# A change to a kernel

A Trainium2 kernel in Tile. Each change is traced through the code before it is run; then its result is given, and at the end why.

## The inputs

From the reference program:

~~~python
D_MODEL = 1024
BATCH = 1
SEQ = 512
DEPTH = 2
HEAD_DIM = 64
A_HEADS = 8
A_KV_HEADS = 2
B_GROUPS = ((128, 1), (512, 4), (2048, 16))
B_HEADS_PER_GROUP = 4
B_HEADS = len(B_GROUPS) * B_HEADS_PER_GROUP
GRID_W = 64
ROPE_THETA = 10000.0
Q_BLOCK = 128
N_EXPERTS = 16
N_GROUPS = 4
EXPERTS_PER_GROUP = N_EXPERTS // N_GROUPS
TOP_K = 2
D_EXPERT = 256
LN_EPS = 1e-5
RMS_EPS = 1e-6
DN_ALPHA = (2.0 * DEPTH) ** 0.25
DN_BETA = (8.0 * DEPTH) ** -0.25
A_Q = A_HEADS * HEAD_DIM
A_KV = A_KV_HEADS * HEAD_DIM
B_W = B_HEADS * HEAD_DIM
B_OUT = B_HEADS_PER_GROUP * HEAD_DIM
N_IN = A_Q + 2 * A_KV + 3 * B_W + 2 * D_MODEL
IN_SPLITS = (A_Q, A_Q + A_KV, A_Q + 2 * A_KV, A_Q + 2 * A_KV + B_W,
             A_Q + 2 * A_KV + 2 * B_W, A_Q + 2 * A_KV + 3 * B_W)
kernel_name = "hybrid_gqa_dilated_moe_encoder"
_drawn_inputs = setup_inputs
def setup_inputs(seed: int = 0) -> dict:
    key = jax.random.key(seed)
    ks = jax.random.split(key, 24)
    f32 = jnp.float32
    n = lambda k, shape, sc: jax.random.normal(k, shape, f32) * sc
    d = D_MODEL
    return {
        "x": n(ks[0], (BATCH, SEQ, d), 1.0),
        "c": n(ks[1], (BATCH, d), 1.0),
        "w_ada": n(ks[2], (DEPTH, d, 6 * d), 0.5 * d ** -0.5),
        "b_ada": n(ks[3], (DEPTH, 6 * d), 0.02),
        "w_in": n(ks[4], (DEPTH, d, N_IN), d ** -0.5),
        "q_norm_g": 1.0 + n(ks[5], (DEPTH, HEAD_DIM), 0.02),
        "k_norm_g": 1.0 + n(ks[6], (DEPTH, HEAD_DIM), 0.02),
        "w_branch_a": n(ks[7], (DEPTH, A_Q, d), A_Q ** -0.5),
        "w_branch_b": n(ks[8], (DEPTH, B_OUT, d), B_OUT ** -0.5),
        "w_out": n(ks[9], (DEPTH, d, d), DN_BETA * d ** -0.5),
        "ln1_g": 1.0 + n(ks[10], (DEPTH, d), 0.02),
        "ln1_b": n(ks[11], (DEPTH, d), 0.02),
        "w_router": n(ks[12], (d, N_EXPERTS), d ** -0.5),
        "router_bias": n(ks[13], (N_EXPERTS,), 0.01),
        "w_exp_gate": n(ks[14], (DEPTH, N_EXPERTS, d, D_EXPERT), d ** -0.5),
        "w_exp_up": n(ks[15], (DEPTH, N_EXPERTS, d, D_EXPERT), d ** -0.5),
        "w_exp_down": n(ks[16], (DEPTH, N_EXPERTS, D_EXPERT, d), DN_BETA * D_EXPERT ** -0.5),
        "ln2_g": 1.0 + n(ks[17], (DEPTH, d), 0.02),
        "ln2_b": n(ks[18], (DEPTH, d), 0.02),
    }
def setup_inputs(seed=0):
    import zlib
    import numpy as np
    out = dict(_drawn_inputs(seed))
    spreads = {}
    factors = {'b_ada': 4.042, 'q_norm_g': 25.739, 'k_norm_g': 25.245, 'router_bias': 3.338}
    for name, (base, spread) in spreads.items():
        noise = np.random.default_rng([zlib.crc32(name.encode()), seed]).standard_normal(out[name].shape)
        drawn = base * np.exp(spread * noise) if base else spread * noise
        out[name] = __import__('jax').numpy.asarray(drawn.astype(out[name].dtype))
    for name, factor in factors.items():
        out[name] = (out[name] * factor).astype(out[name].dtype)
    return out
~~~

## The kernel

This version passes the check below. Parts that the changes do not touch are left out, as marked.

~~~python
from contextlib import ExitStack
import numpy as np
import concourse.bass as bass
import concourse.tile as tile
from concourse import mybir
F32 = mybir.dt.float32
F32R = mybir.dt.float32r
BF16 = mybir.dt.bfloat16
I32 = mybir.dt.int32
AF = mybir.ActivationFunctionType
OP = mybir.AluOpType
X = mybir.AxisListType.X
PSUM = bass.MemoryType.PSUM
DRAM = bass.MemoryType.DRAM
P = 128
S = 512
D = 1024
NT = S // P
DEPTH = 2
HD = 64
NE = 16
NG = 4
CAP = 128
LIM = CAP
ALPHA = float((2.0 * DEPTH) ** 0.25)
# ... lines 26 to 30 left out
def constants():
    parts = []
    off = [0]
    def add(name, a):
# ... lines 35 to 41 left out
    row = np.repeat(np.arange(S // 64), 64).astype(np.float32)
    col = np.tile(np.arange(64), S // 64).astype(np.float32)
# ... lines 44 to 61 left out
    add("tp1", np.tile(np.arange(1, NT + 1), (P, 1)))
    add("iota", np.tile(p, (P, 1)))
    add("low", np.tile(np.tril(np.ones((4, 4)), -1).reshape(1, 16), (P, 1)))
    sel = np.zeros((P, 2, P))
# ... lines 66 to 70 left out
def build(tc, A, out, dbg=None):
    nc = tc.nc
    dbg = dbg or {}
    with ExitStack() as es:
        pool = lambda **k: es.enter_context(tc.tile_pool(**k))
        cst = pool(name="cst", bufs=1)
        wp = pool(name="wp", bufs=2)
        fp = pool(name="fp", bufs=NF4)
        rp = pool(name="rp", bufs=NROW)
        ep = pool(name="ep", bufs=NE8)
        sp = pool(name="sp", bufs=5)
        sm = pool(name="sm", bufs=4)
        ps = pool(name="ps", bufs=1, space=PSUM)
        dr = pool(name="dr", bufs=1, space=DRAM)
        V, ACT, PE, PO, SY = nc.vector, nc.scalar, nc.tensor, nc.gpsimd, nc.sync
        def f4(name, shape, dt=F32):
            return fp.tile([P] + list(shape), dt, tag="f4", name=name)
        def e8(name, shape, dt=F32):
            return ep.tile([P] + list(shape), dt, tag="e8", name=name)
        def sc(name, shape, dt=F32, p=P):
            return sp.tile([p] + list(shape), dt, tag="sc", name=name)
        def small(name, shape, dt=F32, bufs=4, p=P):
            return sm.tile([p] + list(shape), dt, tag=name, name=name, bufs=bufs)
        def pmm(shape, name="mm"):
            return ps.tile(shape, F32, tag="mm", name=name, bufs=2)
        def ptp(shape, name="tp", dt=F32):
            return ps.tile(shape, dt, tag="tp", name=name, bufs=2)
        def pat(shape, name="at"):
            return ps.tile(shape, F32, tag="at", name=name, bufs=4)
        def tcols(t):
            return slice(t * P, (t + 1) * P)
# ... lines 102 to 106 left out
        SY.dma_start(craw, A["c"].rearrange("o (k p) -> p (o k)", p=P))
        ACT.activation(cond, craw, AF.Sigmoid)
        V.tensor_mul(cond, cond, craw)
        xt = []
        for t in range(NT):
            z = f4(f"x{t}", [D])
            SY.dma_start(z, A["x"][0][tcols(t), :])
            xt.append(z)
        csrc = A["consts"]
# ... lines 116 to 127 left out
        PO.dma_start(trib, csrc[:, _COLS["tri"][0]:_COLS["tri"][0] + P])
        oneb = cst.tile([P, P], BF16, name="oneb")
        V.memset(oneb, 1.0)
        low = ct["low"].rearrange("p (i j) -> p i j", i=4)[:, None]
        selr = cst.tile([P, 2, P], F32R, name="selr")
        mhalf = ct["mhalf"]
        selc = sc("selc", [2, P])
        ACT.dma_start(selc, csrc[:, _COLS["sel"][0]:_COLS["sel"][0] + 2 * P].rearrange("p (a b) -> p a b", a=2))
        V.tensor_copy(selr, selc)
        iotab = cst.tile([P, P], BF16, name="iotab")
        PO.dma_start(iotab, csrc[:, _COLS["iota"][0]:_COLS["iota"][0] + P])
        brows = sc("brows", [P])
        ACT.dma_start(brows[0:96, :], A["b_ada"].rearrange("l (c n) -> (l c) n", n=P))
        bcol = cst.tile([P, 96], F32, name="bcol")
        pb = ptp([P, 96])
# ... lines 143 to 149 stand in the diff
        mcol = {(l, k): cst.tile([P, 8], F32, name=f"mc{l}_{k}") for l in range(DEPTH) for k in range(6)}
# ... lines 151 to 161 stand in the diff
            if big:
                h = a // 2
                Hb = e8("wHb", shape, F32R)
                Lb = e8("wLb", shape, F32R)
            for i in range(a // h):
                s = slice(i * h, (i + 1) * h)
                if big:
                    H, L = Hb[:, s], Lb[:, s]
                else:
                    H = wp.tile([P, h] + shape[1:], F32R, tag="wH", name="wH", bufs=NWH)
                    L = wp.tile([P, h] + shape[1:], F32R, tag="wL", name="wL", bufs=NWH)
# ... lines 173 to 180 stand in the diff
            n = len(ks)
            for i, k in enumerate(ks):
                lH, lL = lf(k)
                rH, rL = rf(k)
                PE.matmul(o, lhsT=lH, rhs=rH, start=(i == 0), stop=False)
                PE.matmul(o, lhsT=lH, rhs=rL, start=False, stop=False)
                PE.matmul(o, lhsT=lL, rhs=rH, start=False, stop=(i == n - 1))
        def row_load(src):
            r = rp.tile([P, D], F32, tag="row", name="row")
            ACT.dma_start(r, src.to_broadcast([P, D]))
            return r
        def ada_raw(l, c, h, m, tag="raw"):
            if tag == "e8":
                raw = e8("eraw", [m, 512])
            else:
                raw = wp.tile([P, m, 512], F32, tag="raw", name="araw", bufs=NRAW)
            SY.dma_start(raw, A["w_ada"][l, h * m * P:(h + 1) * m * P, c * 512:(c + 1) * 512]
                         .rearrange("(k p) n -> p k n", p=P))
            return raw
        def ada_mac(acc, raw, k0, m, first, skip=0):
            for k in range(skip, m):
                ck = cond[:, k0 + k:k0 + k + 1]
                if first and k == skip:
                    last = V.tensor_scalar(acc, raw[:, k, :], ck, None, op0=OP.mult)
                else:
                    last = V.scalar_tensor_tensor(acc, raw[:, k, :], ck, acc, op0=OP.mult, op1=OP.add)
            return last
        def ada_acc(l, c):
            acc = sp.tile([P, 512], F32, tag="acc", name="acc", bufs=2)
# ... lines 210 to 239 left out
        def parts(src, lo, hi):
# ... lines 241 to 243 left out
            for i in range(2):
                a, b = max(lo, 512 * i), min(hi, 512 * i + 512)
                if a < b:
                    r.append((src[i][:, a - 512 * i:b - 512 * i], slice(a, b)))
            return r
        def stats(src):
            st = small("st", [2, 6])
            for i in range(2):
                V.bn_stats(st[:, i, :], parts(src, i * 512, (i + 1) * 512)[0][0])
            mv = small("mv", [2])
            V.bn_aggr(mv, st.rearrange("p a b -> p (a b)"))
            r = pool_rsqrt("rstd", mv[:, 1:2], LN_EPS, 1.0, 1)
            nb = small("nb", [1])
            PO.tensor_scalar(nb, mv[:, 0:1], r, -1.0, op0=OP.mult, op1=OP.mult)
            return mv[:, 0:1], r, nb
        issued = {}
        def norm(src, name, g, b, st=None, cut=None):
            cut = cut or CUT
            m, r, nb = st or stats(src)
            n = f4(name, [D])
            for p, z in parts(src, cut, D):
                issued["act"] = ACT.activation(n[:, z], p, AF.Identity, bias=nb, scale=r)
            for p, z in parts(src, 0, cut):
                V.scalar_tensor_tensor(n[:, z], p, m, g[:, z], op0=OP.subtract, op1=OP.mult)
            a, z = slice(0, cut), slice(cut, D)
            issued["dve"] = V.scalar_tensor_tensor(n[:, a], n[:, a], r, b[:, a], op0=OP.mult, op1=OP.add)
            if cut < D:
                PO.tensor_tensor(n[:, z], n[:, z], g[:, z], op=OP.mult)
                PO.tensor_tensor(n[:, z], n[:, z], b[:, z], op=OP.add)
            return n
        def plain(src, dst, st=None):
            m, r, nb = st or stats(src)
            ACT.activation(dst, src, AF.Identity, bias=nb, scale=r)
        def transposes(src, dst, n, w=P):
            for i in range(n):
# ... lines 279 to 285 stand in the diff
            zT = [f4(f"zT{i}", [2, S]) for i in range(4)]
            for t in range(NT):
                plain(xt[t], xt[t])
                for q in range(2):
                    p = ptp([P, 4, P])
                    transposes(lambda i: xt[t][:, (4 * q + i) * P:(4 * q + i + 1) * P], p, 4)
                    for j in range(2):
                        (ACT.copy if j else V.tensor_copy)(zT[2 * q + j][:, :, tcols(t)], p[:, 2 * j:2 * j + 2, :])
            tags = ["raw"] * 4 + ["e8"] * 4
            prev = None
            for c in (2, 3, 0, 1):
                raw = ada_raw(0, c, 0, 4, tags.pop(0))
                part = ada_cols(lambda k: raw[:, k], lambda k: cond[:, k:k + 1], NPE)
                acc = sp.tile([P, 512], F32, tag="acc", name="acc", bufs=2)
                ada_mac(acc, raw, 0, 4, True, skip=NPE)
                i = ada_mac(acc, ada_raw(0, c, 1, 4, tags.pop(0)), 4, 4, False)
                if prev:
                    with tc.issue_after(i.ins):
                        ada_col(0, *prev)
                prev = c, acc, part
            hH = [f4(f"hH{i}", [2, S], F32R) for i in range(4)]
            hL = [f4(f"hL{i}", [2, S], F32R) for i in range(4)]
            def apply(k):
                z, H, L = (u[k // 2][:, k % 2, :] for u in (zT, hH, hL))
                i = V.tensor_scalar(z, z, mcol[0, 1][:, k:k + 1], mcol[0, 0][:, k:k + 1], op0=OP.mult, op1=OP.add)
                ACT.copy(H, z)
                (PO if k % 2 else V).tensor_tensor(L, z, H.bitcast(F32), op=OP.subtract)
                return i
            W = w_block(0, 0)
            for k in range(4):
                i = apply(k)
            with tc.issue_after(i.ins):
# ... lines 318 to 320 left out
            return hH, hL, W
        def head_next(l):
            hH = [f4(f"hH{i}", [2, S], F32R) for i in range(4)]
            hL = [f4(f"hL{i}", [2, S], F32R) for i in range(4)]
            def tile_in(t, x, st):
                z = f4("hn", [D])
                plain(x, z, st)
                F = f4("hF", [8, P])
                for q in range(2):
# ... lines 330 to 335 left out
                    for j in range(2 * q, 2 * q + 2):
                        f, H, L = F[:, 2 * j:2 * j + 2, :], hH[j][:, :, tcols(t)], hL[j][:, :, tcols(t)]
# ... lines 338 to 340 left out
        def layer(l, hH, hL, W0, after=None):
# ... lines 342 to 369 left out
            for b in range(3):
                W = wblk(256 * b) if b else W0
# ... lines 372 to 393 left out
            def fill_b():
                for g in range(3):
                    qkb = e8("qkB", [4, S])
                    for which, lst in ((0, qB), (1, kB)):
                        W = wblk(768 + 768 * which + 256 * g)
# ... lines 399 to 407 left out
                    W = wblk(2304 + 256 * g)
# ... lines 409 to 426 left out
            def fill_g():
                for j in range(4):
                    dst = e8("gate", [4, S])
                    for b in range(2):
                        W = wblk(3072 + 512 * j + 256 * b)
# ... lines 432 to 448 left out
            def rope(t):
                src = qk[t]
# ... lines 451 to 515 left out
                    AV[h] = [rp.tile([P, 2, S], F32, tag="row", name=f"pT{i}") for i in range(2)]
# ... lines 517 to 552 left out
                bt = rp.tile([P, w], F32, tag="row", name="biasB")
# ... lines 554 to 630 left out
            rows = [rp.tile([P, 2, S], F32, tag="row", name=f"st{i}")[0:4] for i in range(2)]
# ... lines 632 to 661 left out
            wrow = [rp.tile([P, 2, S], F32R, tag="row", name=f"wr{i}")[0:8] for i in range(2)]
# ... lines 663 to 679 left out
            wb = A["w_branch_b"][l]
            bH = f4("bH", [2, S], F32R)
            bL = f4("bL", [2, S], F32R)
            def join():
                for i in range(2):
                    for g in range(3):
                        p = pat([P, S], "fb")
                        PE.matmul(p, lhsT=selr[0:8, i, :], rhs=wrow[g], start=True, stop=True)
                        V.tensor_mul(oB[g][:, i, :], oB[g][:, i, :], p)
                    PO.tensor_tensor(oB[0][:, i, :], oB[0][:, i, :], oB[1][:, i, :], op=OP.add)
                    V.tensor_add(oB[0][:, i, :], oB[0][:, i, :], oB[2][:, i, :])
                    dump(f"bT{l}", oB[0][:, i, :], lambda a: a[i * P:(i + 1) * P])
                    ACT.copy(bH[:, i, :], oB[0][:, i, :])
                    V.tensor_sub(bL[:, i, :], oB[0][:, i, :], bH[:, i, :].bitcast(F32))
            for b in range(2):
                if b == 1:
                    join()
                WA = wsplit(wa[:, 512 * b:512 * b + 512].rearrange("(k p) n -> p k n", p=P), [4, 512])
                for c in range(4):
                    p = pmm([P, S])
                    gemm3(p, range(4), lambda k: WA(k, slice(c * P, (c + 1) * P)),
                          lambda k: (aH[k // 2][:, k % 2, :], aL[k // 2][:, k % 2, :]))
                    V.tensor_mul(gates[b][:, c, :], p, gates[b][:, c, :])
            mH = [f4(f"mH{i}", [2, S], F32R) for i in range(4)]
            mL = [f4(f"mL{i}", [2, S], F32R) for i in range(4)]
            for b in range(2):
                WB = wsplit(wb[:, 512 * b:512 * b + 512].rearrange("(k p) n -> p k n", p=P), [2, 512])
                for c in range(4):
                    ch = 4 * b + c
                    p = pmm([P, S])
                    gemm3(p, range(2), lambda k: WB(k, slice(c * P, (c + 1) * P)), lambda k: (bH[:, k, :], bL[:, k, :]))
                    ga, gb = gates[b][:, c, :], gates[2 + b][:, c, :]
                    V.tensor_mul(gb, p, gb)
                    (PO if c % 2 else V).tensor_tensor(ga, ga, gb, op=OP.add)
                    dump(f"mT{l}", ga, lambda a: a[ch * P:(ch + 1) * P])
# ... lines 715 to 720 stand in the diff
            xr = []
            for t in range(NT):
                z = f4(f"xr{t}", [D])
                ACT.dma_start(z, (A["x"][0] if l == 0 else xdr)[tcols(t), :])
                ACT.mul(z, z, ALPHA)
                xr.append(z)
            WO = [wsplit(A["w_out"][l][:, 256 * b:256 * b + 256].rearrange("(k p) n -> p k n", p=P), [8, 256], big=(b >= 2))
                  for b in range(4)]
# ... lines 729 to 734 stand in the diff
                cb = slice(256 * b, 256 * b + 256)
                p = pmm([P, 256])
                gemm3(p, range(8), lambda k: (mH[k // 2][:, k % 2, tcols(t)], mL[k // 2][:, k % 2, tcols(t)]),
                      lambda k: WO[b](k, slice(0, 256)))
                y = sc("mix", [256])
                V.tensor_mul(y, p, r_g1[:, cb])
                PO.tensor_tensor(xr[t][:, cb], xr[t][:, cb], y, op=OP.add)
            for t in range(NT):
                out_block(t, 0)
            for t in range(NT):
                for b in range(1, 4):
                    out_block(t, b)
# ... lines 747 to 769 stand in the diff
            g4 = lambda z: z.rearrange("p t (g e) -> p (t g) e", g=NG)
            cmp = sc("cmp", [2, NTG, 4, 4])
            def ranks(v, n, dst):
                d, e = cmp[:, 0, 0:n], cmp[:, 1, 0:n]
                V.tensor_tensor(d, v[:, :, None, :].to_broadcast([P, n, 4, 4]), v[:, :, :, None].to_broadcast([P, n, 4, 4]),
                                op=OP.subtract)
                V.scalar_tensor_tensor(e, d, 0.0, low.to_broadcast([P, n, 4, 4]), op0=OP.is_equal, op1=OP.mult)
                V.scalar_tensor_tensor(d, d, 0.0, e, op0=OP.is_gt, op1=OP.add)
                V.reduce_sum(dst, d, axis=X)
            rank = rt("rank", [NTG, 4])
            ranks(g4(sel), NTG, rank)
            top = rt("top", [NTG, 4])
            V.scalar_tensor_tensor(top, rank, 2.0, g4(sel), op0=OP.is_lt, op1=OP.mult)
            gs = rt("gs", [NT, NG])
            V.reduce_sum(gs.rearrange("p t g -> p (t g)"), top, axis=X)
            gr = rt("gr", [NT, NG])
            ranks(gs, NT, gr)
            V.scalar_tensor_tensor(rank, gr.rearrange("p t g -> p (t g)")[:, :, None].to_broadcast([P, NTG, 4]), 8.0, rank,
                                   op0=OP.mult, op1=OP.add)
            te = lambda z: z.rearrange("p (t g) e -> p t (g e)", t=NT)
            asgb = small("asgb", [NT, NE], BF16, bufs=1)
            V.tensor_scalar(asgb, te(rank), 2.0, None, op0=OP.is_lt)
            o1, o2 = rt("o1", [NTG, 4]), rt("o2", [NTG, 4])
            for k, o in enumerate((o1, o2)):
                V.tensor_scalar(o, rank, float(k), None, op0=OP.is_equal)
            pos = pat([P, NT + 1, NE], "pos")
            for t in range(NT):
                for u in range(t):
                    PE.matmul(pos[:, t, :], lhsT=oneb, rhs=asgb[:, u, :], start=(u == 0), stop=False)
                PE.matmul(pos[:, t, :], lhsT=trib, rhs=asgb[:, t, :], start=(t == 0), stop=True)
            for u in range(NT):
                PE.matmul(pos[:, NT, :], lhsT=oneb, rhs=asgb[:, u, :], start=(u == 0), stop=(u == NT - 1))
            posf = rt("posf", [NT + 1, NE])
            V.tensor_copy(posf, pos)
            tmp = rt("tmp", [NT, NE])
# ... lines 805 to 808 left out
            src = small("src", [2, NT, 2, NE], BF16, bufs=1)
# ... lines 810 to 820 left out
            row = rt("row", [NE])
# ... lines 822 to 826 left out
            order1 = V.tensor_scalar(tidx, vidx, 1, None, op0=OP.logical_shift_right)
            for k, o in enumerate((o1, o2)):
                V.tensor_mul(tmp, te(o), sco)
                V.reduce_sum(sv[:, k, 1, :], tmp, axis=X)
            den = rt("den", [NT])
            V.tensor_add(den, sv[:, 0, 1, :], sv[:, 1, 1, :])
            V.reciprocal(den, den)
            gt = rt("gt", [2, NT])
            V.tensor_mul(gt, sv[:, :, 1, :], den[:, None, :].to_broadcast([P, 2, NT]))
            gm = rt("gm", [2, NT])
            V.tensor_scalar(gm, sv[:, :, 0, :], float(LIM), None, op0=OP.is_lt)
            V.tensor_mul(gm, gm, gt)
            go = rt("go", [2, NT])
            V.tensor_sub(go, gt, gm)
            cnt = rt("cnt", [1])
            V.reduce_max(cnt, posf[:, NT, :], axis=X)
            cnti = small("cnti", [1], I32, bufs=1)
            V.tensor_copy(cnti, cnt)
            r_g2 = row_load(moddr[l, 5])
            y_ins, YE = [], []
            XE, XS, WD = {}, {}, {}
            def x_load(e):
                xe = f4("xe", [D])
                PO.memset(xe, 0.0)
                PO.indirect_dma_start(
                    out=xe, out_offset=None, in_=h2d,
                    in_offset=bass.IndirectOffsetOnAxis(ap=tidx[:, e:e + 1], axis=0),
                    bounds_check=S - 1, oob_is_err=False)
                XE[e] = xe
            def x_split(e):
                xe = XE.pop(e)
                xH = f4("xH", [8, P], F32R)
                xL = f4("xL", [8, P], F32R)
                for q in range(2):
                    p = ptp([P, 4, P])
                    transposes(lambda i: xe[:, (4 * q + i) * P:(4 * q + i + 1) * P], p, 4)
                    split_ps(p, xH[:, 4 * q:4 * q + 4, :], xL[:, 4 * q:4 * q + 4, :])
# ... lines 864 to 885 stand in the diff
                p = ptp([P, 2, P])
# ... lines 887 to 903 stand in the diff
                for o in y_ins:
                    tc.declare_no_dep(st.ins, o.ins, reason="rows are distinct")
                y_ins.append(st)
            G = f4("G", [NKEEP, NT, P])
            def keep_weights():
                for i in range(NKEEP):
                    e = NE - NKEEP + i
                    we = rt("we", [2, NT])
                    for k, o in enumerate((o1, o2)):
                        V.tensor_mul(we[:, k], te(o)[:, :, e], gm[:, k])
                        V.tensor_sub(gm[:, k], gm[:, k], we[:, k])
                    V.tensor_add(we[:, 0], we[:, 0], we[:, 1])
                    a = sc("ae", [NT, P])
                    p = ptp([P, NT, P])
                    for t in range(NT):
# ... lines 919 to 924 stand in the diff
            for e in range(NE):
                if e + AHEAD < NE:
# ... lines 927 to 932 stand in the diff
                x_up(e)
                if e + 1 < NE:
                    x_split(e + 1)
            ys = []
            for t in range(NT):
                for k in range(2):
# ... lines 939 to 999 stand in the diff
            W0 = w_block(l + 1, 0) if nxt else None
            Y, XO = {}, {}
            def combine(t):
                y = [pat([P, 512], "y") for _ in range(2)]
                for j in range(2):
                    js = slice(512 * j, 512 * j + 512)
                    PE.matmul(y[j], lhsT=ident, rhs=x1[t][:, js], start=True, stop=False)
                    for i in range(NKEEP):
                        PE.matmul(y[j], lhsT=G[:, i, t, :], rhs=YE[i][:, js], start=False, stop=(i == NKEEP - 1))
                Y[t] = y, stats(y)
            def finish(t):
                y, st = Y.pop(t)
                n = norm(y, "xo", r_g, r_b, st, CUT2)
                SY.dma_start((xdr if nxt else out[0])[tcols(t), :], n)
                XO[t] = n, nxt and stats(n)
            for i in range(NT + 2):
                if i < NT:
                    combine(i)
                if 1 <= i <= NT:
                    finish(i - 1)
                if nxt and i >= 2:
                    nxt[2](i - 2, *XO.pop(i - 2))
            return nxt and (*nxt[:2], W0, issued["dve"])
        h = head_first(xt)
        for l in range(DEPTH):
            h = layer(l, *h)
# ... lines 1026 to 1036 stand in the diff
CUT = 896
NPE = 1
CUT2 = 1024
ADA = ((4, 5, 8, 9, 6, 7, 10, 11, 14, 15, 12, 13, 16, 17), (8, 9, 6, 7, 10, 11))
NWH = 6
_INS = ["x", "c", "w_ada", "b_ada", "w_in", "q_norm_g", "k_norm_g", "w_branch_a", "w_branch_b", "w_out",
        "ln1_g", "ln1_b", "w_router", "router_bias", "w_exp_gate", "w_exp_up", "w_exp_down", "ln2_g", "ln2_b"]
def kernel(**inputs):
    import concourse.bacc as bacc
    from concourse.bass_utils import run_bass_kernel_spmd
    nc = bacc.Bacc("TRN2", target_bir_lowering=False, num_devices=1)
    arrays, A = {}, {}
    for name in _INS:
        a = np.ascontiguousarray(inputs[name])
        arrays[f"in_{name}"] = a
        A[name] = nc.dram_tensor(f"in_{name}", a.shape, mybir.dt.from_np(a.dtype), kind="ExternalInput").ap()
    a = constants()
    arrays["in_consts"] = a
    A["consts"] = nc.dram_tensor("in_consts", a.shape, F32, kind="ExternalInput").ap()
    out = nc.dram_tensor("out_0", (1, S, D), F32, kind="ExternalOutput").ap()
    with tile.TileContext(nc) as tc:
        build(tc, A, out)
    r = run_bass_kernel_spmd(nc, [arrays], core_ids=[0])
    return r.results[0]["out_0"]
~~~

## The check

Each version is built for the chip and then run in the instruction-level simulator with its race detector on. The run must end, and the outputs must be finite and agree with the reference within bounds. A version can fail by a data race, a semaphore race, a deadlock, NaN or inf, wrong values, a read of memory that it has not written, or a refusal by the build. The simulator fills memory that was never written with NaN and refuses most reads of bytes that still belong to an earlier tile. Tile gives a tile its slot at its first write; tiles of one tag take their slots in the order in which the code first writes them, while other ready work may be reordered; a deadlock over slots is found when the kernel is built.

## Change 1, to the kernel above

~~~diff
--- before.py
+++ after.py
@@ -143,7 +143,6 @@
         PE.transpose(pb, brows[0:96, :], ident[0:96, 0:96])
         V.tensor_copy(bcol, pb)
         wrt = cst.tile([P, 8, NE], F32, name="wrt")
-        ACT.dma_start(wrt, A["w_router"].rearrange("(k p) e -> p k e", p=P))
         rbias = cst.tile([P, NE], F32, name="rbias")
         ACT.dma_start(rbias, A["router_bias"][None, :].to_broadcast([P, NE]))
         y2 = dr.tile([2 * S, D], F32, name="y2")
@@ -151,11 +150,17 @@
         moddr = {(l, k): dr.tile([1, D], F32, name=f"mod{l}_{k}") for l in range(DEPTH) for k in range(2, 6)}
         xdr = dr.tile([S, D], F32, name="xdr")
         def wraw(src, shape, tag="raw"):
+            if tag in ("f4", "row"):
+                n = 1024 // shape[1]
+                raws = [(fp if tag == "f4" else rp).tile([P, n] + shape[1:], F32, tag=tag, name="raw4") for _ in range(shape[0] // n)]
+                for i, raw in enumerate(raws):
+                    SY.dma_start(raw, src[:, i * n:(i + 1) * n])
+                return lambda s: raws[s.start // n][:, s.start % n:s.start % n + s.stop - s.start]
             raw = wp.tile([P] + shape, F32, tag="raw", name="raw", bufs=NRAW) if tag == "raw" else e8("raw8", shape)
             SY.dma_start(raw, src)
-            return raw
+            return lambda s: raw[:, s]
         def wsplit(src, shape, big=False, tag="raw", behind=()):
-            raw = wraw(src, shape, tag)
+            raw = src if callable(src) else wraw(src, shape, tag)
             a = shape[0]
             h = 512 // shape[1] if shape[1] < 512 else 1
             hs = []
@@ -173,8 +178,8 @@
                 with ExitStack() as order:
                     for z in behind:
                         order.enter_context(tc.issue_after(z.ins))
-                    ACT.copy(H, raw[:, s])
-                    V.tensor_sub(L, raw[:, s], H.bitcast(F32))
+                    ACT.copy(H, raw(s))
+                    V.tensor_sub(L, raw(s), H.bitcast(F32))
                 hs.append((H, L))
             return lambda k, c: tuple(z[:, k % h, c] for z in hs[k // h])
         def gemm3(o, ks, lf, rf):
@@ -279,7 +284,7 @@
                 PE.transpose(dst[:, i, :], src(i), ident)
         def split_ps(p, H, L):
             ACT.copy(H, p)
-            V.tensor_sub(L, p, H.bitcast(F32))
+            return V.tensor_sub(L, p, H.bitcast(F32))
         def w_block(l, c):
             return wsplit(A["w_in"][l][:, c:c + 256].rearrange("(k p) n -> p k n", p=P), [8, 256])
         def head_first(xt):
@@ -715,6 +720,20 @@
                     Hm, Lm = mH[ch // 2][:, ch % 2, :], mL[ch // 2][:, ch % 2, :]
                     ACT.copy(Hm, ga)
                     V.tensor_sub(Lm, ga, Hm.bitcast(F32))
+            ACT.dma_start(wrt, A["w_router"].rearrange("(k p) e -> p k e", p=P))
+            ones = sc("ones", [P])
+            V.memset(ones, 1.0)
+            wsh = sc("wsh", [8, NE])
+            col = lambda k: mcol[l, k][:, :, None].to_broadcast([P, 8, NE])
+            V.tensor_mul(wsh, wrt, col(3))
+            V.tensor_mul(wrt, wrt, col(4))
+            pr = ptp([P, 2, NE])
+            for i, w in enumerate((wrt, wsh)):
+                for k in range(8):
+                    PE.matmul(pr[:, i], lhsT=ones, rhs=w[:, k, :], start=(k == 0), stop=(k == 7))
+            rrow = small("rrow", [NE], bufs=1)
+            V.tensor_copy(rrow, pr[:, 1])
+            V.scalar_tensor_tensor(wrt, pr[:, 0:1].to_broadcast([P, 8, NE]), -1.0 / D, wrt, op0=OP.mult, op1=OP.add)
             r_g1 = row_load(moddr[l, 2])
             r_g = row_load(A["ln1_g"][l:l + 1, :])
             r_b = row_load(A["ln1_b"][l:l + 1, :])
@@ -729,6 +748,8 @@
             r_sc2 = row_load(moddr[l, 4])
             r_sh2 = row_load(moddr[l, 3])
             lg = pat([P, NT, NE], "lg")
+            rt = lambda n, shape: small("rt_" + n, shape, bufs=1)
+            sco = rt("sco", [NT, NE])
             h2d = dr.tile([S, D], F32, name=f"h2d{l}")
             x1 = []
             def out_block(t, b):
@@ -747,23 +768,29 @@
                 n = norm(xr[t], "x1", r_g, r_b)
                 dump(f"x1_{l}", n, lambda a: a[tcols(t)])
                 x1.append(n)
-                order0 = [issued["act"]]
-                n2 = norm(n, "h2", r_sc2, r_sh2)
+                hT = f4("x1T", [8, P])
+                for q in range(2):
+                    p = ptp([P, 4, P])
+                    transposes(lambda i: n[:, (4 * q + i) * P:(4 * q + i + 1) * P], p, 4)
+                    c = ACT.copy(hT[:, 4 * q:4 * q + 4, :], p)
+                for k in range(8):
+                    PE.matmul(lg[:, t, :], lhsT=hT[:, k, :], rhs=wrt[:, k, :], start=(k == 0), stop=(k == 7))
+                st = stats(n)
+                V.scalar_tensor_tensor(sco[:, t], lg[:, t], st[1], rrow, op0=OP.mult, op1=OP.add)
+                n2 = norm(n, "h2", r_sc2, r_sh2, st)
                 dump(f"h2_{l}", n2, lambda a: a[tcols(t)])
                 SY.dma_start(h2d[tcols(t), :], n2)
-                order0.append(issued["dve"])
-                hT = f4("h2T", [8, P])
-                for q in range(2):
-                    p = ptp([P, 4, P])
-                    transposes(lambda i: n2[:, (4 * q + i) * P:(4 * q + i + 1) * P], p, 4)
-                    c = ACT.copy(hT[:, 4 * q:4 * q + 4, :], p)
-                with tc.issue_after(c.ins):
-                    ACT.mul(n, n, ALPHA)
-                for k in range(8):
-                    PE.matmul(lg[:, t, :], lhsT=hT[:, k, :], rhs=wrt[:, k, :], start=(k == 0), stop=(k == 7))
-            rt = lambda n, shape: small("rt_" + n, shape, bufs=1)
-            sco = rt("sco", [NT, NE])
-            ACT.activation(sco, lg, AF.Sigmoid)
+                order0 = [issued["act"], issued["dve"]]
+                ACT.mul(n, n, ALPHA)
+            PRE = {}
+            def x_src(e, w):
+                if (e, w) in PRE:
+                    return PRE.pop((e, w))
+                return A["w_exp_" + w][l, e].rearrange("(k p) n -> p k n", p=P)
+            x_shape = lambda w: [2, D] if w == "down" else [8, 256]
+            for e, w, tag in AHEADW:
+                PRE[e, w] = wraw(x_src(e, w), x_shape(w), tag)
+            ACT.activation(sco, sco, AF.Sigmoid)
             sel = rt("sel", [NT, NE])
             V.tensor_add(sel, sco, rbias[:, None, :].to_broadcast([P, NT, NE]))
             NTG = NT * NG
@@ -864,22 +891,21 @@
                 XS[e] = xH, xL
             def x_prod(e, w):
                 xH, xL = XS[e]
-                W = wsplit(A[w][l, e].rearrange("(k p) n -> p k n", p=P), [8, 256],
-                           tag="e8" if (e, w[6:]) in E8RAW else "raw")
+                W = wsplit(x_src(e, w), x_shape(w))
                 p = pmm([P, 256])
                 gemm3(p, range(8), lambda k: (xH[:, k, :], xL[:, k, :]), lambda k: W(k, slice(0, 256)))
                 return p
             def x_gate(e):
-                p = x_prod(e, "w_exp_gate")
+                p = x_prod(e, "gate")
                 a = sc("ea", [256])
                 ACT.activation(a, p, AF.Silu)
                 WD[e] = a
             def x_up(e):
                 a = WD[e]
-                p = x_prod(e, "w_exp_up")
+                p = x_prod(e, "up")
                 XS.pop(e)
                 V.tensor_mul(a, a, p)
-                W = wsplit(A["w_exp_down"][l, e].rearrange("(k p) n -> p k n", p=P), [2, D], big=True, behind=order0 if e == 0 else [order1] if e == 1 else [])
+                W = wsplit(x_src(e, "down"), x_shape("down"), big=True, behind=order0 if e == 0 else [order1] if e == 1 else [])
                 WD[e] = a, W
             def x_down(e):
                 a, W = WD.pop(e)
@@ -887,17 +913,17 @@
                 transposes(lambda i: a[:, i * P:(i + 1) * P], p, 2)
                 eH = sc("eH", [2, P], F32R)
                 eL = sc("eL", [2, P], F32R)
-                split_ps(p, eH, eL)
+                marks = [split_ps(p, eH, eL)]
                 keep = e >= NE - NKEEP
                 ye = rp.tile([P, D], F32, tag="row", name="yk") if keep else f4("ye", [D])
                 for j in range(2):
                     js = slice(512 * j, 512 * j + 512)
                     p = pmm([P, 512])
                     gemm3(p, range(2), lambda k: (eH[:, k, :], eL[:, k, :]), lambda k: W(k, js))
-                    V.tensor_mul(ye[:, js], p, r_g2[:, js])
+                    marks.append(V.tensor_mul(ye[:, js], p, r_g2[:, js]))
                 if keep:
                     YE.append(ye)
-                    return
+                    return marks
                 st = PO.indirect_dma_start(
                     out=y2, out_offset=bass.IndirectOffsetOnAxis(ap=vidx[:, e:e + 1], axis=0),
                     in_=ye, in_offset=None, bounds_check=2 * S - 1, oob_is_err=False)
@@ -919,6 +945,57 @@
                         V.tensor_scalar(a[:, t], iotab, posf[:, t, e:e + 1], we[:, 0, t:t + 1], op0=OP.is_equal, op1=OP.mult)
                         PE.transpose(p[:, t], a[:, t], ident)
                     ACT.copy(G[:, i], p)
+            def overflow():
+                rv = nc.values_load(cnti[0:1, 0:1], min_val=0, max_val=S,
+                                    skip_runtime_bounds_check_because="a count of tokens")
+                with tc.If(rv > LIM):
+                    ovf = te(top)
+                    for k, o in enumerate((o1, o2)):
+                        V.tensor_mul(tmp, te(o), go[:, k, :, None].to_broadcast([P, NT, NE]))
+                        if k == 0:
+                            V.tensor_copy(ovf, tmp)
+                        else:
+                            V.tensor_add(ovf, ovf, tmp)
+                    with tc.For_i(0, NE, 1) as e:
+                        fg = wp.tile([P, 8, 256], F32, tag="raw", name="fg", bufs=NRAW)
+                        SY.dma_start(fg, A["w_exp_gate"][l][bass.ds(e, 1)].rearrange("o (k p) n -> p (o k) n", p=P))
+                        fu = wp.tile([P, 8, 256], F32, tag="raw", name="fu", bufs=NRAW)
+                        SY.dma_start(fu, A["w_exp_up"][l][bass.ds(e, 1)].rearrange("o (k p) n -> p (o k) n", p=P))
+                        fd = wp.tile([P, 2, D], F32, tag="raw", name="fd", bufs=NRAW)
+                        SY.dma_start(fd, A["w_exp_down"][l][bass.ds(e, 1)].rearrange("o (k p) n -> p (o k) n", p=P))
+                        for t in range(NT):
+                            xe = rp.tile([P, D], F32, tag="row", name="fx")
+                            SY.dma_start(xe, h2d[tcols(t), :])
+                            xT = rp.tile([P, 8, P], F32, tag="row", name="fxT")
+                            for q in range(2):
+                                p = ptp([P, 4, P])
+                                transposes(lambda i: xe[:, (4 * q + i) * P:(4 * q + i + 1) * P], p, 4)
+                                V.tensor_copy(xT[:, 4 * q:4 * q + 4, :], p)
+                            pg = pmm([P, 256])
+                            pu = pmm([P, 256])
+                            for q, w in ((pg, fg), (pu, fu)):
+                                for k in range(8):
+                                    PE.matmul(q, lhsT=xT[:, k, :], rhs=w[:, k, :], start=(k == 0), stop=(k == 7))
+                            fm = rp.tile([P, D], F32, tag="row", name="fm")
+                            a = fm[:, 0:256]
+                            ACT.activation(a, pg, AF.Silu)
+                            V.tensor_mul(a, a, pu)
+                            V.tensor_scalar(a, a, ovf[:, t, 0:1], None, op0=OP.mult)
+                            p = ptp([P, 2, P])
+                            transposes(lambda i: a[:, i * P:(i + 1) * P], p, 2)
+                            aT2 = fm[:, 256:512].rearrange("p (k n) -> p k n", k=2)
+                            V.tensor_copy(aT2, p)
+                            for j in range(2):
+                                js = slice(512 * j, 512 * j + 512)
+                                py = pmm([P, 512])
+                                for k in range(2):
+                                    PE.matmul(py, lhsT=aT2[:, k, :], rhs=fd[:, k, js], start=(k == 0), stop=(k == 1))
+                                yt = fm[:, 512:1024]
+                                V.tensor_mul(yt, py, r_g2[:, js])
+                                V.tensor_add(x1[t][:, js], x1[t][:, js], yt)
+                        sh = sel
+                        V.tensor_copy(sh[:, :, 0:NE - 1], ovf[:, :, 1:NE])
+                        V.tensor_copy(ovf[:, :, 0:NE - 1], sh[:, :, 0:NE - 1])
             for e in range(AHEAD):
                 x_load(e)
             x_split(0)
@@ -927,6 +1004,8 @@
                     x_load(e + AHEAD)
                 if e == EKEEP:
                     keep_weights()
+                if e == EIF:
+                    overflow()
                 x_gate(e)
                 if e > 0:
                     x_down(e - 1)
@@ -939,61 +1018,17 @@
                     y = f4("y", [D])
                     SY.dma_start(y, y2[t * 2 * P:(t + 1) * 2 * P, :].rearrange("(p k) d -> p k d", k=2)[:, k])
                     ys.append((t, k, y))
-            if not EARLY:
-                x_down(NE - 1)
-            for t, k, y in ys:
-                V.scalar_tensor_tensor(x1[t], y, gm[:, k, t:t + 1], x1[t], op0=OP.mult, op1=OP.add)
-            if EARLY:
-                x_down(NE - 1)
-            rv = nc.values_load(cnti[0:1, 0:1], min_val=0, max_val=S,
-                                skip_runtime_bounds_check_because="a count of tokens")
-            with tc.If(rv > LIM):
-                ovf = te(top)
-                for k, o in enumerate((o1, o2)):
-                    V.tensor_mul(tmp, te(o), go[:, k, :, None].to_broadcast([P, NT, NE]))
-                    if k == 0:
-                        V.tensor_copy(ovf, tmp)
-                    else:
-                        V.tensor_add(ovf, ovf, tmp)
-                with tc.For_i(0, NE, 1) as e:
-                    fg = wp.tile([P, 8, 256], F32, tag="raw", name="fg", bufs=NRAW)
-                    SY.dma_start(fg, A["w_exp_gate"][l][bass.ds(e, 1)].rearrange("o (k p) n -> p (o k) n", p=P))
-                    fu = wp.tile([P, 8, 256], F32, tag="raw", name="fu", bufs=NRAW)
-                    SY.dma_start(fu, A["w_exp_up"][l][bass.ds(e, 1)].rearrange("o (k p) n -> p (o k) n", p=P))
-                    fd = wp.tile([P, 2, D], F32, tag="raw", name="fd", bufs=NRAW)
-                    SY.dma_start(fd, A["w_exp_down"][l][bass.ds(e, 1)].rearrange("o (k p) n -> p (o k) n", p=P))
-                    for t in range(NT):
-                        xe = f4("fx", [D])
-                        SY.dma_start(xe, h2d[tcols(t), :])
-                        xT = f4("fxT", [8, P])
-                        for q in range(2):
-                            p = ptp([P, 4, P])
-                            transposes(lambda i: xe[:, (4 * q + i) * P:(4 * q + i + 1) * P], p, 4)
-                            V.tensor_copy(xT[:, 4 * q:4 * q + 4, :], p)
-                        pg = pmm([P, 256])
-                        pu = pmm([P, 256])
-                        for q, w in ((pg, fg), (pu, fu)):
-                            for k in range(8):
-                                PE.matmul(q, lhsT=xT[:, k, :], rhs=w[:, k, :], start=(k == 0), stop=(k == 7))
-                        a = sc("fa", [256])
-                        ACT.activation(a, pg, AF.Silu)
-                        V.tensor_mul(a, a, pu)
-                        V.tensor_scalar(a, a, ovf[:, t, 0:1], None, op0=OP.mult)
-                        p = ptp([P, 2, P])
-                        transposes(lambda i: a[:, i * P:(i + 1) * P], p, 2)
-                        aT2 = sc("faT", [2, P])
-                        V.tensor_copy(aT2, p)
-                        for j in range(2):
-                            js = slice(512 * j, 512 * j + 512)
-                            py = pmm([P, 512])
-                            for k in range(2):
-                                PE.matmul(py, lhsT=aT2[:, k, :], rhs=fd[:, k, js], start=(k == 0), stop=(k == 1))
-                            yt = sc("fy", [512])
-                            V.tensor_mul(yt, py, r_g2[:, js])
-                            V.tensor_add(x1[t][:, js], x1[t][:, js], yt)
-                    sh = sel
-                    V.tensor_copy(sh[:, :, 0:NE - 1], ovf[:, :, 1:NE])
-                    V.tensor_copy(ovf[:, :, 0:NE - 1], sh[:, :, 0:NE - 1])
+            def rows_in(n):
+                for _ in range(2 * n):
+                    t, k, y = ys.pop(0)
+                    (PO if t >= PROWS else V).scalar_tensor_tensor(x1[t], y, gm[:, k, t:t + 1], x1[t], op0=OP.mult, op1=OP.add)
+            if SPLIT[0]:
+                rows_in(SPLIT[0])
+            marks = x_down(NE - 1)
+            for n, m in zip(SPLIT[1:], marks):
+                if n:
+                    with tc.issue_after(m.ins):
+                        rows_in(n)
             r_g = row_load(A["ln2_g"][l:l + 1, :])
             r_b = row_load(A["ln2_b"][l:l + 1, :])
             nxt = head_next(l + 1) if l + 1 < DEPTH else None
@@ -1026,11 +1061,13 @@
 NF4 = 16
 NE8 = 5
 NROW = 5
-EARLY = 1
-EKEEP = 5
+SPLIT = (1, 1, 0, 2)
+PROWS = 4
+EKEEP = 2
+EIF = 5
 NKEEP = 2
 NRAW = 4
-E8RAW = ((2, "gate"), (2, "up"))
+AHEADW = ((0, "gate", "raw"), (0, "up", "raw"), (0, "down", "raw"), (1, "gate", "raw"), (1, "up", "f4"), (1, "down", "f4"), (2, "gate", "e8"), (2, "up", "e8"))
 RLAG = 1
 RSTEP = 1
 AHEAD = 2
~~~

### Trace

1. The hunks, in order.
- The `wrt` load leaves the prologue.
- `wraw` returns a slicing function and gains an "f4"/"row" branch with 4 KiB pieces. `wsplit` accepts such a function. `split_ps` returns its instruction.
- New router fold per layer: reload of `wrt`, `ones` and `wsh` (tag "sc"), `pr` (tag "tp"), `rrow`, `mcol[l,3]`, `mcol[l,4]`.
- `sco` is filled per tile from `lg` (tag "at"). The transposes read `n` instead of `n2`.
- `PRE` prefetches eight weights into "raw", "f4" and "e8".
- `x_prod` and `x_up` take `x_src`. `x_down` returns `marks`.
- The overflow block moves to `e == EIF` (5), and its "f4" and "sc" tiles move to tag "row".
- `rows_in` with `SPLIT`, and new constants.

2. Slicing. For (1,"up","f4"), shape [8,256], n = 4, giving two tiles [P,4,256]. `wsplit` has h = 2, so the slices 0:2, 2:4, 4:6, 6:8 map to raws[0][0:2], raws[0][2:4], raws[1][0:2], raws[1][2:4]. For (1,"down","f4"), shape [2,1024], n = 1 and h = 1, so slice 1:2 maps to raws[1][0:1]. Every index lies inside its tile.

3. Router fold. With z the normalised n, h2 = z·sc + sh and the logit is rstd·Σ(n−m)·sc·w + Σ sh·w. Subtracting (1/D)·Σ sc·w from each weight gives Σ n·w' = Σ n·sc·w − m·Σ sc·w, which matches. `wsh` reads `wrt` before the in-place scale in program order. `wrt` is reloaded each layer, and the layout `(k p)` matches the transposed `hT`. The writer of `mcol[l,3]` and `mcol[l,4]`, and whether column 4 carries the same "+1" as `moddr[l,4]`, is left out. Only the allocation over `range(6)` is printed.

4. PSUM flags and operands. The group for `pr[:,0]` ends before `start` of `pr[:,1]`. The Trainium skill, "PSUM — Partial Sum Buffer", states that the first matmul of a group clears the bits and keeps the data, so `pr[:,0]` stays readable. `lg[:, t]` behaves alike. Each new VectorE instruction has at most one PSUM tensor input (`pr` or `lg`). With `PROWS = 4` and t ≤ 3, `rows_in` always runs on VectorE. `ACT.mul(n, n, ALPHA)` is written after every reader of the unscaled `n`, so the tile tracking orders it.

5. Do the prefetches fit "raw" (4 slots)? They take gate0, up0, down0, gate1, which are split in that order in `x_gate(0)`, `x_up(0)`, `x_gate(1)`. The next "raw" tile is down2, in `x_up(2)`, after all four are consumed.

6. "e8" (5 slots). `WO[2]` and `WO[3]` hold four slots until the last `out_block`. gate2 takes the fifth and up2 waits for a WO release that depends on nothing later. Then down0 H and L make 4, and down1 H makes 5. down1 L needs a release. gate2 is released by its split in `x_gate(2)`, which needs only "wH"/"wL" slots, and down0 is released by `x_down(0)`, written before `x_up(1)`. No cycle forms.

7. "f4" (16 slots) during the experts. Before `x_gate(0)`: x1 ×4, prefetch ×4, xe0, xe1, xH0, xL0, xe2 = 13 at most. At `x_split(1)` up to xe1, xe2, xH1, xL1 plus 8 = 12. The prefetch tiles go at `x_up(1)`. `G` arrives at e = 2. At e = 5, before `overflow()`: x1 ×4, G, xe6, xe7, xH5, xL5 = 9. At the end: x1 ×4, G and y ×8 = 13, with xH15 and xL15 already read by `x_up(15)`. The output loop of the attention starts with mH/mL 8 and xr 4, plus x1, x1T and h2, and each trip trades one xr for one x1. That stays within 16.

8. What is live when `overflow()` is traced at e = 5? `tc.If` is scheduled as one unit, so instructions written after it cannot run inside it, and a tile whose reader is scheduled after the block keeps its slot throughout. At that point `x_up(4)` has run and `x_down(4)` has not. It stands after `x_gate(5)`.
- "row" (5): `r_g2` is live. `r_g1`, `r_g`, `r_b`, `r_sc2`, `r_sh2` were last read in the output loop, and the "yk" tiles come at e = 14 and 15. Four slots are free, and per t the block needs fx, fxT, fm = 3.
- "raw" (4): down4 was split in `x_up(4)`, so none is live. The block needs fg, fu, fd = 3.
- "mm" (2): the product of `x_up(4)` was read by `V.tensor_mul(a, a, p)`. pg and pu take both slots and are released before py.
- "tp" (2): `split_ps` in `x_split(5)` released both.
- "sc" and "e8": `ea` and down4 are live, but the block allocates neither tag.
All demands fit.

9. Reads inside the block. `cnti`, `go`, `o1`, `o2`, `r_g2` and `h2d` are written before the loop over e. `keep_weights` at e = 2 changes `gm` only, and `go` was formed earlier. `top`, `sel` and `tmp` are overwritten as scratch. The printed later code reads `gm`, `vidx`, `tidx` and `G`, none of those three. `fm` is written in the order [0:256], [256:512], [512:1024], and each range is written before its read. The addition into `x1[t]` happens after the ALPHA scale and commutes with the later row additions. The average load is 1024/16 = 64 against `LIM` 128, so the body may not run at all.

10. Order edges. `ys` holds 8 entries. `SPLIT` = (1,1,0,2) pops 2 before `x_down(15)`. `marks` has 3 entries (expert 15 is kept), so 2 more are popped after the split and 4 after the last multiply, 8 in total. Can an edge close a cycle? The later rows wait on `marks`, and `marks` depend on down15, "sc", "tp" and "mm" slots and a "row" slot (r_g2, yk14, yk15 = 3), none of which a y tile holds. The y loads read `y2` after the scatters of experts 0 to 13, the last of which is written at e = 14. `order0` now names the last h2 instructions, both earlier than `x_up(0)`, whose split waits only for the WO slots.

11. After the experts, the ln2 rows bring "row" to r_g2, yk ×2, r_g, r_b = 5, equal to `NROW`. `w_block(l+1, 0)` finds "raw" free.

12. Weighing. No printed line gives a certain fault. Possible faults: a read of unwritten `mcol[l,3]` or `mcol[l,4]`, or a missing "+1" there, which hangs on unprinted lines. Another is a slot deadlock around the moved `If`, which the counts in step 8 close. Last is a routing flip from the changed rounding of the logits. The riskiest new access is `col(4)`, backed in print only by the allocation `for k in range(6)`. The forecast is a pass with moderate confidence.

Verdict before the run: it passes the check (chance of passing: 62 in 100).

### Result

The version passed the check.

## Why change 1 passed

A near version deadlocked:

~~~text
DeadlockException: Deadlock detected!
Tile rt_we_6011 (needed by I-6012, InstTensorTensor from kernel.py::913) is waiting for a slot of tag 'rt_we' (without tag= or offset=, a tile's tag is its name) of pool 'sm' (bufs=1); all of that tag's slots are held by rt_we_5994.
Tile fa_5519 (needed by I-5463, BassTileConditionalBlock from kernel.py::925) is waiting for a slot of tag 'sc' of pool 'sp' (bufs=5); only 1 of that tag's slots is held (by ea_5354), but this control-flow block can't start until as many are free as its body uses.
If the tiles on a line above must be live at the same time, raise bufs= for their tag or give some of them another tag.
[cut]
~~~

From that version to this one (the hunks that bear on the fault; 12 others are left out):

~~~diff
--- before.py
+++ after.py
@@ -939,7 +965,7 @@
                         SY.dma_start(fd, A["w_exp_down"][l][bass.ds(e, 1)].rearrange("o (k p) n -> p (o k) n", p=P))
                         for t in range(NT):
-                            xe = f4("fx", [D])
+                            xe = rp.tile([P, D], F32, tag="row", name="fx")
                             SY.dma_start(xe, h2d[tcols(t), :])
-                            xT = f4("fxT", [8, P])
+                            xT = rp.tile([P, 8, P], F32, tag="row", name="fxT")
                             for q in range(2):
                                 p = ptp([P, 4, P])
@@ -951,5 +977,6 @@
                                 for k in range(8):
                                     PE.matmul(q, lhsT=xT[:, k, :], rhs=w[:, k, :], start=(k == 0), stop=(k == 7))
-                            a = sc("fa", [256])
+                            fm = rp.tile([P, D], F32, tag="row", name="fm")
+                            a = fm[:, 0:256]
                             ACT.activation(a, pg, AF.Silu)
                             V.tensor_mul(a, a, pu)
@@ -957,5 +984,5 @@
                             p = ptp([P, 2, P])
                             transposes(lambda i: a[:, i * P:(i + 1) * P], p, 2)
-                            aT2 = sc("faT", [2, P])
+                            aT2 = fm[:, 256:512].rearrange("p (k n) -> p k n", k=2)
                             V.tensor_copy(aT2, p)
                             for j in range(2):
@@ -964,5 +991,5 @@
                                 for k in range(2):
                                     PE.matmul(py, lhsT=aT2[:, k, :], rhs=fd[:, k, js], start=(k == 0), stop=(k == 1))
-                                yt = sc("fy", [512])
+                                yt = fm[:, 512:1024]
                                 V.tensor_mul(yt, py, r_g2[:, js])
                                 V.tensor_add(x1[t][:, js], x1[t][:, js], yt)
@@ -976,8 +1003,8 @@
                 if e + AHEAD < NE:
                     x_load(e + AHEAD)
+                if e == EKEEP:
+                    keep_weights()
                 if e == EIF:
                     overflow()
-                if e == EKEEP:
-                    keep_weights()
                 x_gate(e)
                 if e > 0:
@@ -1030,10 +1062,11 @@
 NE8 = 5
 NROW = 5
-EARLY = 1
-EKEEP = 5
-EIF = 3
+SPLIT = (1, 1, 0, 2)
+PROWS = 4
+EKEEP = 2
+EIF = 5
 NKEEP = 2
 NRAW = 4
-E8RAW = ((2, "gate"), (2, "up"))
+AHEADW = ((0, "gate", "raw"), (0, "up", "raw"), (0, "down", "raw"), (1, "gate", "raw"), (1, "up", "f4"), (1, "down", "f4"), (2, "gate", "e8"), (2, "up", "e8"))
 RLAG = 1
 RSTEP = 1
~~~

The risk is `overflow()` inside the expert loop. The message says of the near version's block that it can't start until as many "sc" slots are free as its body uses.

At `e == EIF`, the `ea` tile of the previous expert holds an "sc" slot, and its reader `x_down(e - 1)` is written after the block. In the near version the body took `fa`, `faT` and `fy` from "sc" (16 tiles over four trips, 5 slots). The block waited for `ea_5354`, whose release waited for the block. The `rt_we` line is likely a consequence: with `EIF = 3` and `EKEEP = 5`, the "sc" tile `ae` of `keep_weights` was written after the block's. The kernel before the change used the same "sc" tiles, but its block stood after `x_down(NE - 1)`, with no `ea` live.

The line `fm = rp.tile([P, D], F32, tag="row", name="fm")` and its three slices take "sc" out of the body, and `EKEEP = 2` puts `keep_weights` ahead of the block. On "row" the body has 12 tiles and `r_g2` holds one slot of 5. Why the 4 free slots suffice is not shown: the block itself reads `r_g2`, which may exempt that slot, but the message does not give the counting rule. The pass settles nothing about the chip (not run).

The trace in hindsight. The forecast was right. Step 8 decided it: `ea` is live, "but the block allocates neither tag".

Step 8's "row" count (3 needed, 4 free) rested on a guess at how the builder sizes a block: the same count gives the near version 4 "sc" tiles per trip (`fa`, `faT` and `fy` twice) against 4 free slots, and it deadlocked. Step 12 ranked `col(4)` above the `If` slots, where the near version failed. Step 3 rested on left-out lines; the pass settles that `mcol[l,3]` and `mcol[l,4]` are written and scaled adequately, and that routing agrees within bounds on these inputs. Whether the overflow body executed stays open.

To carry over. When a `tc.If` block moves into the middle of a pipelined loop, list every tag its body allocates and check whether a tile of that tag is written before the block and still read after it. A per-trip count of live tiles against free slots did not predict the block's demand here.
